# A change to a kernel

A Trainium2 kernel in raw Bass. Each change is traced through the code before it is run; then its result is given, and at the end why.

## The inputs

From the reference program:

~~~python
D_MODEL = 1024
BATCH = 1
SEQ = 256
DEPTH = 1
HEAD_DIM = 64
MIX_WIDTH = D_MODEL
RWKV_WIDTH = MIX_WIDTH // 2
MOBA_WIDTH = MIX_WIDTH - RWKV_WIDTH
RWKV_HEADS = RWKV_WIDTH // HEAD_DIM
MOBA_HEADS = MOBA_WIDTH // HEAD_DIM
DECAY_LORA = max(32, int(round(1.8 * D_MODEL ** 0.5 / 32)) * 32)
AAA_LORA = max(32, int(round(1.8 * D_MODEL ** 0.5 / 32)) * 32)
GATE_LORA = max(32, int(round(0.6 * D_MODEL ** 0.8 / 32)) * 32)
RWKV_LN_EPS = 64e-5
RWKV_PROJ = 3 * RWKV_WIDTH + DECAY_LORA + AAA_LORA + GATE_LORA
MOBA_PROJ = 3 * MOBA_WIDTH
IN_COLS = RWKV_PROJ + MOBA_PROJ
MOBA_BLOCK = 256
MOBA_TOPK = 3
MOBA_QUERY_CHUNK = 16
N_EXPERTS = 32
TOP_K = 4
D_FF = D_MODEL
SWIGLU_LIMIT = 7.0
SWIGLU_ALPHA = 1.702
EXPERT_ROWS = 128
NORM_EPS = 1e-6
N_MIXERS = 2
N_MEM = 256
MEM_HEADS = 4
MEM_HD = 64
SB_HEADS = 12
SB_HD = 64
SB_BLOCK = 128
HG_HEADS = 6
HG_DK = 128
HG_DV = 128
HG_CHUNK = 64
D_FF_2 = 4 * D_MODEL
D_MIX = SB_HEADS * SB_HD + MEM_HEADS * MEM_HD
LN_EPS = 1e-5
def setup_inputs(seed=0):
    out = dict(first_inputs(seed))
    for name, value in second_inputs(seed + 1).items():
        if name != "x":
            out[name + "_2"] = value
    return out
def setup_inputs(seed=0):
    import zlib
    import numpy as np
    out = dict(_drawn_inputs(seed))
    spreads = {}
    factors = {'norm1_g': 3.438,
     'rwkv_w_up': 8.0,
     'rwkv_k_k': 25.269,
     'rwkv_k_a': 3.539,
     'rwkv_ln_g': 18.589,
     'rwkv_ln_b': 45.591,
     'q_norm_g': 8.0,
     'k_norm_g': 8.0,
     'b_router': 30.878,
     'b_gate_up': 62.231,
     'b_down': 64.0,
     'ln_ffn_b_2': 2.782,
     'norm2_g': 4.894}
    for name, (base, spread) in spreads.items():
        noise = np.random.default_rng([zlib.crc32(name.encode()), seed]).standard_normal(out[name].shape)
        drawn = base * np.exp(spread * noise) if base else spread * noise
        out[name] = __import__('jax').numpy.asarray(drawn.astype(out[name].dtype))
    for name, factor in factors.items():
        out[name] = (out[name] * factor).astype(out[name].dtype)
    return out
~~~

## The kernel

This version passes the check below. Parts that the changes do not touch are left out, as marked.

~~~python
from contextlib import ExitStack
import math
import numpy as np
import concourse.bass as bass
from concourse import mybir
F32 = mybir.dt.float32
I32 = mybir.dt.int32
ALU = mybir.AluOpType
ACT = mybir.ActivationFunctionType
AX = mybir.AxisListType
P = 128
D = 1024
T = 256
KT = D // P
TT = T // P
HD = 64
RW = 512
RT = RW // P
LOW, GLOW = 64, 160
LORA = 2 * LOW + GLOW
E_N = 32
FF = 1024
SB_W = 768
FF2 = 4096
BIG = -1.0e30
EXP_HALF = math.exp(-0.5)
ATT_SCALE = HD ** -0.5
ALPHA = 2.0 ** 0.25
CAP = 64
RING = 8
PRO_RING = 4
SLOT = 4096
UNROLL = 4
CHUNKS_E = 12
HALVES = 2 * RING
HALF = SLOT // 2
N_MOE = E_N * CHUNKS_E
TOP_K = 4
N_ITEM = E_N + (T * TOP_K - 1) // CAP + 1
N_PRO = 21
N_POST = 24
LEVELS = [1, 2, 4, 8, 16, 32, 64]
ROW = {}
# ... lines 44 to 48 left out
N_ROWS = _r
ROW2 = {"lnm_g": N_ROWS, "lnm_b": N_ROWS + 8, "lnf_g": N_ROWS + 16, "lnf_b": N_ROWS + 24}
N_ROWS2 = 32
MILESTONES = {
# ... lines 53 to 68 left out
class Chain:
    def __init__(self, eng, sem):
        self.eng, self.sem, self.n = eng, sem, 0
    def add(self, ins):
        self.n += 1
        ins.then_inc(self.sem, 1)
    def wait(self):
        self.eng.wait_ge(self.sem, self.n)
    def link(self, ins):
        self.add(ins)
        self.wait()
def build(nc, a, out):
    ctx = ExitStack()
    with ctx:
        def sb(name, shape, dt=F32):
            return ctx.enter_context(nc.sbuf_tensor(name, shape, dt))
        sems = {}
        def S(name):
            if name not in sems:
                sems[name] = ctx.enter_context(nc.semaphore(name))
            return sems[name]
        passed = {e: 0 for e in MILESTONES}
        def mark(name):
            e = next(e for e in MILESTONES if name in MILESTONES[e])
            assert MILESTONES[e][passed[e]] == name, (e, name)
            passed[e] += 1
            return S(f"{e}_milestones"), 1
        def at(name):
            e = next(e for e in MILESTONES if name in MILESTONES[e])
            return S(f"{e}_milestones"), MILESTONES[e].index(name) + 1
        ring = sb("ring", [P, RING, SLOT])
        ident = sb("ident", [P, P])
        ones = sb("ones", [P, P])
# ... lines 102 to 112 left out
        par = sb("par", [P, N_ROWS + N_ROWS2])
        b_rout = sb("b_rout", [1, E_N])
        w_rout = sb("w_rout", [P, KT, E_N])
        mods = sb("mods", [P, 48])
        sc1 = sb("sc1", [P, KT])
        sc2 = sb("sc2", [P, KT])
        sigc = sb("sigc", [P, KT])
        rstd = sb("rstd", [P, T])
        small = sb("small", [P, 64])
        qmid = sb("qmid", [P, RT * TT])
        fac = sb("fac", [P, RT])
        logit = sb("logit", [P, TT, E_N])
        prob = sb("prob", [P, TT, E_N])
        wt = sb("wt", [P, TT, E_N])
        selm = sb("selm", [P, TT, E_N])
        posm = sb("posm", [P, TT, E_N])
# ... lines 129 to 136 left out
        xT = sb("xT", [P, KT, T])
        hT = sb("hT", [P, KT, T])
        tok = sb("tok", [P, TT, D])
        yT = sb("yT", [P, KT, T])
        work = sb("work", [P, 6560])
        psum = ctx.enter_context(nc.psum_tensor("psum", [P, 8, 512], F32))
        def B(i):
            return psum[:, i, :]
        ws = ring[:, PRO_RING:RING, :].rearrange("p a b -> p (a b)")
        def view(base, off, shape):
            n = int(np.prod(shape))
            v = base[:, off:off + n]
            if len(shape) == 1:
                return v
            names = "abcd"[:len(shape)]
            kw = {names[i]: shape[i] for i in range(len(shape))}
            return v.rearrange(f"p ({' '.join(names)}) -> p {' '.join(names)}", **kw)
        hT_f = hT[:, :, :].rearrange("p a b -> p (a b)")
        tok_f = tok[:, :, :].rearrange("p a b -> p (a b)")
        work_f = work[:, :]
# ... lines 157 to 209 left out
        zs = view(ws, 8192, [2, 3 * P])
        ee = view(ws, 8960, [2, 3 * P])
        sp = view(ws, 9728, [2, 3 * P])
        dd = view(ws, 10496, [2, 3 * P])
        ms = view(ws, 11264, [2, 2, T])
        mpt = view(ws, 12288, [2, 2, T])
        hid = view(ws, 0, [32, T])
        fr = view(ws, 8192, [2, 2, T])
        def bank2(i):
            return B(i).rearrange("p (a b) -> p a b", a=2)
        def chunk_cols(w, c0, n):
            return w[:, c0:c0 + n].rearrange("(k p) n -> p k n", p=P)
        W_IN = [(1536, LORA), (512, 512), (0, 512), (1024, 512), (1824, 512), (2336, 512), (2848, 512)]
        def pro_slot(n):
            return (n + 3) % PRO_RING
        def slot8(s, n=512):
            return ring[:, s, 0:KT * n].rearrange("p (k n) -> p k n", k=KT)
        def moe_slot(m):
            return (m + 2 * PRO_RING) % HALVES
# ... lines 229 to 231 left out
        def _(sp_):
            def load(dst, src, sem):
                nc.sync.dma_start(dst, src).then_inc(sem, 16)
            for n in range(N_PRO):
                if n >= PRO_RING:
                    sp_.wait_ge(S("halves_used"), 2 * (n - PRO_RING + 1))
                s = pro_slot(n)
                if n < 12:
# ... lines 240 to 245 left out
            def moe_src(e, j):
                if j < KT:
                    return a["w_gate_up"][0, e, P * j:P * (j + 1), :]
                return a["w_down"][0, e, 2 * P * (j - KT):2 * P * (j - KT + 1), :].rearrange("(k p) n -> p k n", p=P)
            def moe_src_dyn(e, j):
                if j < KT:
                    return a["w_gate_up"][0, bass.ds(e, 1), P * j:P * (j + 1), :].rearrange("o p n -> p (o n)")
                return a["w_down"][0, bass.ds(e, 1), 2 * P * (j - KT):2 * P * (j - KT + 1), :].rearrange(
                    "o (k p) n -> p (o k) n", p=P)
            def moe_dst(m):
                s, j = moe_slot(m), m % CHUNKS_E
                return rhalf[:, s, :] if j < KT else rhalf[:, s, :].rearrange("p (k n) -> p k n", k=2)
            sp_.wait_ge(S("work_space_free"), 1)
            for m in range(HALVES):
                if m >= 2 * PRO_RING:
                    sp_.wait_ge(S("halves_used"), 2 * (N_PRO - PRO_RING + (m // 2 - PRO_RING) + 1))
                load(moe_dst(m), moe_src(m // CHUNKS_E, m % CHUNKS_E), S(f"moe_in{moe_slot(m)}"))
            sp_.wait_ge(*at("npass_ready"))
            def freed(j, g):
                if j < KT:
                    sp_.wait_ge(S("e_gu"), g * 9 + [1, 2, 3, 4, 5, 6, 9, 9][j])
                else:
                    sp_.wait_ge(S("e_down"), g * 4 + (j - KT + 1))
            def last_of(e):
                return sp_.value_load(last_pass[0:1, bass.ds(e, 1)], min_val=0, max_val=N_ITEM - 2)
# ... lines 271 to 286 left out
            g = last_of(E_N - 1)
            for n in range(N_POST):
                s = n % PRO_RING
                if n < PRO_RING:
                    freed(CHUNKS_E - 2 * PRO_RING + 2 * n + 1, g)
                else:
                    sp_.wait_ge(S("halves_used"), 2 * (N_PRO + n - PRO_RING + 1))
                if n < 5:
                    src, dst = chunk_cols(a["w_in_sb_2"][0], 512 * n, 512), slot8(s)
                elif n == 5:
                    src, dst = chunk_cols(a["w_mem_kv_2"][0], 0, 512), slot8(s)
                elif n < 8:
                    src, dst = chunk_cols(a["w_out_2"][0], 512 * (n - 6), 512), slot8(s)
                elif n < 16:
                    src, dst = chunk_cols(a["w_up_2"][0], 512 * (n - 8), 512), slot8(s)
                else:
                    r0 = 512 * (n - 16)
                    src = a["w_down_2"][0, r0:r0 + 512, :].rearrange("(k p) n -> p k n", p=P)
                    dst = ring[:, s, :].rearrange("p (k n) -> p k n", k=4)
                load(dst, src, S(f"post_in{s}"))
            sp_.wait_ge(S("out_ready_a"), 2)
            sp_.wait_ge(S("out_ready_d"), 2)
            nc.sync.dma_start(out[0].rearrange("(i p) d -> p i d", p=P), tok[:, :, :]).then_inc(S("out_stored"), 16)
            sp_.wait_ge(S("out_stored"), 16)
        @block.gpsimd
        def _(g):
            ch = Chain(g, S("pool_chain"))
            g_ = nc.gpsimd
            g_.memset(prow, 0.0).then_inc(S("prow_zero"), 1)
            ch.link(g_.memset(ident[:, :], 0.0))
# ... lines 317 to 327 left out
            for b in range(2):
                ch.link(g_.memset(praw[b][:, :, 0:1], 0.0))
            ch.wait()
            def select(v, pattern, base, mult, op, fill=0.0):
                ch.link(g_.affine_select(out=v, in_=v, pattern=pattern, base=base, channel_multiplier=mult,
                                        compare_op=op, fill=fill))
# ... lines 334 to 354 left out
            ch.link(g_.memset(lvl0n[:, :].rearrange("p (j x) -> p j x", x=2)[:, :, 0:1], -1.0))
            ch.wait()
            select(alibi[:, 0:P], [[-1, P]], 0, 1, ALU.is_ge, BIG)
            select(alibi[:, P:3 * P], [[-1, T]], P, 1, ALU.is_ge, BIG)
# ... lines 359 to 362 left out
            select(v, [[-2, HD], [0, 1]], -1, 1, ALU.is_equal)
            ch.wait()
            for n, b in enumerate(LEVELS):
                v = lvl[:, n, :].rearrange("p (j x) -> p j x", x=2 * b)[:, :, b:2 * b]
# ... lines 367 to 381 left out
        def _(pe):
            mm = nc.tensor.matmul
            def tr(o, i, n=P):
                return nc.tensor.transpose(o, i, ident[0:n, 0:n])
# ... lines 386 to 401 left out
            def arrived(n):
                pe.wait_ge(S(f"pro_in{pro_slot(n)}"), 16 * (sum(pro_slot(x) == pro_slot(n) for x in range(n + 1))))
# ... lines 404 to 505 left out
            def moba_scores(i):
                for par_ in range(2):
                    b, p0 = [(1, 2), (7, 0)][i % 2][par_], HD * par_
                    mm(B(b)[:, 0:P], qk[p0:p0 + HD, i, 0:P], qk[p0:p0 + HD, 4 + i, 0:P], start=True, stop=True)
                    last = mm(B(b)[:, P:3 * P], qk[p0:p0 + HD, i, P:T], qk[p0:p0 + HD, 4 + i, :],
                              start=True, stop=True)
                last.then_inc(S("moba_s"), 1)
# ... lines 513 to 666 left out
            def gather(g):
                pe.wait_ge(S("e_sel"), g)
                for ti in range(TT):
                    for h in range(2):
                        last = mm(B(0)[CAP * h:CAP * (h + 1), :], sel[:, ti, :],
                                  tok[:, ti, 512 * h:512 * (h + 1)], start=ti == 0, stop=ti == TT - 1)
                last.then_inc(S("e_gather"), 1)
            def turn_x(g):
                pe.wait_ge(S("e_xtm"), g)
                for c in range(4):
                    last = tr(B(0)[:, c * P:(c + 1) * P], x_tm[:, c * P:(c + 1) * P])
                last.then_inc(S("e_xturn"), 1)
            def scatter():
                for c in range(4):
                    for h in range(2):
                        m = 4 * h + c
                        last = mm(bank2(4 + m // 2)[:, m % 2, :], ye[CAP * h:CAP * (h + 1), c * P:(c + 1) * P],
                                  selT[CAP * h:CAP * (h + 1), :], start=False, stop=False,
                                  skip_group_check=True)
                return last
# ... lines 687 to 693 left out
                    def landed(c):
                        m = CHUNKS_E * j + c
                        pe.wait_ge(S(f"moe_in{moe_slot(m)}"), i * (16 * 3) + 16 * (m // HALVES + 1))
# ... lines 697 to 709 left out
                        def gate_up(k, u):
                            w = rhalf[:, slots[k], :]
                            for h in range(2):
                                c0 = FF * u + 512 * h
                                ins = mm(B(1 + u)[CAP * h:CAP * (h + 1), :], xe[:, k % 4, k // 4, :],
                                         w[:, c0:c0 + 512], start=False, stop=k == KT - 1)
                            return ins
# ... lines 717 to 750 left out
            g = pe.snap(pg)
            pe.wait_ge(S("e_ye"), g + 1)
            pe.wait_ge(S("e_selT"), g + 1)
            scatter().then_inc(S("moe_done"), 1)
            def arrived2(n):
                pe.wait_ge(S(f"post_in{n % PRO_RING}"), 16 * (n // PRO_RING + 1))
            pe.wait_ge(S("mem_in"), 16)
            for b in range(4):
                for k in (2 * b, 2 * b + 1):
                    for i in range(TT):
                        last = tr(bank2(b)[:, k % 2, i * P:(i + 1) * P], tok[:, i, k * P:(k + 1) * P])
                last.then_inc(S("mem_turned"), 1)
            pe.wait_ge(S("memT_ready"), 4)
            pe.wait_ge(*at("x3_ready"))
            job = 0
            def lin_bank():
                if job >= 4:
                    pe.wait_ge(S("lin_copied"), job - 3)
                return job % 4
            for n in range(6):
                arrived2(n)
                w = slot8(n % PRO_RING)
                for half in range(2):
# ... lines 774 to 784 left out
                    else:
                        src = memT if n == 5 else xT
                        for jj in range(2):
                            for k in range(KT):
                                c0 = (2 * half + jj) * P
                                last = mm(bank2(b)[:, jj, :], w[:, k, c0:c0 + P], src[:, k, :],
                                          start=k == 0, stop=k == KT - 1)
                    last.then_inc(S("halves_used"), 1)
                    job += 1
            pe.wait_ge(S("lin_copied"), 12)
            def sb_scores(i):
                for par_ in range(2):
                    b, p0 = [(4, 5), (0, 1)][i % 2][par_], HD * par_
                    q, k = sbq[p0:p0 + HD, i, :], sbq[p0:p0 + HD, 6 + i, :]
                    mm(B(b)[:, 0:T], k[:, 0:P], q, start=True, stop=True)
                    last = mm(B(b)[:, T:3 * P], k[:, P:T], q[:, P:T], start=True, stop=True)
                last.then_inc(S("sb_s"), 1)
# ... lines 802 to 843 left out
                    h, p0 = 2 * i + par_, HD * par_
                    for mi in range(2):
                        last = mm(B(2 + i)[p0:p0 + HD, 0:T], vmem[:, mi, h * HD:(h + 1) * HD], mpt[:, par_, mi, :],
                                  start=mi == 0, stop=mi == 1)
                last.then_inc(S("mem_o"), 1)
            pe.wait_ge(S("mem_oc"), 2)
            for n in (6, 7):
                arrived2(n)
                w = slot8(n % PRO_RING)
                for half in range(2):
                    b = 4 + 2 * (n - 6) + half
                    for jj in range(2):
                        for k in range(KT):
                            c0 = (2 * half + jj) * P
                            last = mm(bank2(b)[:, jj, :], w[:, k, c0:c0 + P], yT[:, k, :],
                                      start=k == 0, stop=k == KT - 1)
                    last.then_inc(S("halves_used"), 1)
            def ln_sums(r, src_mean, src_var):
                pe.wait_ge(S("ln_z"), r + 1)
                for k in range(KT):
                    last = mm(B(0)[:, 0:T], ones[:, :], src_mean[:, k, :], start=k == 0, stop=k == KT - 1)
                last.then_inc(S("ln_mean"), 1)
                pe.wait_ge(S("ln_sq"), r + 1)
                for k in range(KT):
                    last = mm(B(1)[:, 0:T], ones[:, :], src_var[:, k, :], start=k == 0, stop=k == KT - 1)
                last.then_inc(S("ln_var"), 1)
            ln_sums(0, xT, hT)
            pe.wait_ge(S("ln_done"), 1)
            job = 0
            for n in range(8, 16):
                arrived2(n)
                w = slot8(n % PRO_RING)
                for half in range(2):
                    if job >= 4:
                        pe.wait_ge(S("up_read"), job - 3)
                    b = job % 4
                    for jj in range(2):
                        for k in range(KT):
                            c0 = (2 * half + jj) * P
                            last = mm(bank2(b)[:, jj, :], w[:, k, c0:c0 + P], xT[:, k, :],
                                      start=k == 0, stop=k == KT - 1)
                    last.then_inc(S("halves_used"), 1)
                    job += 1
            for n in range(16, 24):
                arrived2(n)
                w = ring[:, n % PRO_RING, :].rearrange("p (k n) -> p k n", k=4)
                for kk_ in range(4):
                    k = 4 * (n - 16) + kk_
                    pe.wait_ge(S("up_read"), k // 2 + 1)
                    for m in range(KT):
                        last = mm(bank2(4 + m // 2)[:, m % 2, :], w[:, kk_, m * P:(m + 1) * P], hid[:, k, :],
                                  start=k == 0 and m % 2 == 0, stop=k == 31, skip_group_check=True)
                    if kk_ % 2:
                        last.then_inc(S("halves_used"), 1)
            ln_sums(1, xT, hT)
            pe.wait_ge(S("ln_done"), 2)
            for b in range(4):
                for jj in range(2):
                    for i in range(TT):
                        k = 2 * b + jj
                        last = tr(B(4 + b)[:, (i * 2 + jj) * P:(i * 2 + jj + 1) * P], xT[:, k, i * P:(i + 1) * P])
                last.then_inc(S("out_turned"), 1)
        @block.scalar
        def _(ac):
            ch = Chain(ac, S("act_chain"))
            A = nc.scalar.activation
            def dma(dst, src, sem):
                nc.scalar.dma_start(dst, src).then_inc(sem, 16)
            def rows(name):
                v = a[name]
                v = v[0] if len(v.shape) == 2 else v[0].rearrange("a b -> (a b)")
                return v.rearrange("(r c) -> r c", c=P)
# ... lines 916 to 942 left out
            for n, b in enumerate((4, 6)):
                ac.wait_ge(S("x_turned"), b - 3)
                A(xT[:, 2 * (b - 4):2 * (b - 4) + 2, :], bank2(b), ACT.Copy).then_inc(S("xcopy_a"), 1)
                A(hT[:, 2 * (b - 4):2 * (b - 4) + 2, :], bank2(b), ACT.Square).then_inc(S("xsq_a"), 1)
            ac.wait_ge(*at("par_turned"))
            ch.link(A(par[:, :], B(1)[:, 0:N_ROWS + N_ROWS2], ACT.Copy))
            A(sigc[:, :], par[:, ROW["c"]:ROW["c"] + KT], ACT.Sigmoid).then_inc(*mark("sigc_ready"))
            ac.wait_ge(*at("xss"))
            ac.wait_ge(*at("eps_ready"))
            A(rstd[:, :], B(3)[:, 0:T], ACT.Sqrt, bias=small[:, 0:1], scale=1.0 / D).then_inc(S("rs_ready"), 1)
            for n in range(12):
                ac.wait_ge(S("halves_used"), 2 * n + 2)
                if n >= 2:
                    ac.wait_ge(S("ada_turned"), n - 1)
# ... lines 957 to 963 left out
            def proj_copies(dsts):
                nonlocal job
                for dst in dsts:
                    ac.wait_ge(S("halves_used"), 24 + job + 1)
                    b = 1 + job % 4
                    if dst.shape[0] < P:
# ... lines 970 to 1029 left out
            for i in range(RT):
# ... lines 1031 to 1041 left out
                ac.wait_ge(S("moba_o"), i + 1)
                A(yT[:, 4 + i, :], B(5 + i % 2)[:, 0:T], ACT.Copy).then_inc(S("moba_oc"), 1)
            for gi in range(4):
                c, hh = gi // 2, gi % 2
# ... lines 1046 to 1064 left out
            ac.wait_ge(*at("gn_cent"))
            A(gsq, yT[:, 0:RT, :], ACT.Square).then_inc(*mark("gn_sq"))
            ac.wait_ge(*at("gn_var"))
            for j in range(2):
# ... lines 1069 to 1071 left out
            dma(b_down, a["b_down"][0], S("b_down_in"))
            A(hT[:, :, :], xT[:, :, :], ACT.Square).then_inc(*mark("x2sq"))
            ac.wait_ge(*at("x2ss"))
            A(rstd[:, :], B(0)[:, 0:T], ACT.Sqrt, bias=small[:, 0:1], scale=1.0 / D).then_inc(S("rs_ready"), 1)
            ac.wait_ge(S("xn_ready"), 2)
            for k in range(KT):
# ... lines 1078 to 1089 left out
            def x_out(g):
                ac.wait_ge(S("e_gather"), g)
                A(x_tm, B(0), ACT.Copy).then_inc(S("e_xtm"), 1)
            def xe_out(g):
                ac.wait_ge(S("e_xturn"), g)
                A(xe.rearrange("p c h s -> p (c h s)"), B(0), ACT.Copy).then_inc(S("e_xe"), 1)
# ... lines 1096 to 1101 left out
            with ac.Fori(0, total) as g:
                ac.wait_ge(S("e_gate"), g + 1)
                A(sgm, gt, ACT.Sigmoid, scale=1.702).then_inc(S("e_sig"), 1)
                x_out(g + 2)
                ac.wait_ge(S("e_actturn"), g + 1)
                A(act.rearrange("p c h s -> p (c h s)"), B(3), ACT.Copy).then_inc(S("e_actT"), 1)
                xe_out(g + 2)
                ac.wait_ge(S("e_down"), g * 4 + 4)
                A(ye, B(3), ACT.Copy).then_inc(S("e_ye"), 1)
            dma(tok[:, :, :], a["mem_2"][0].rearrange("(i p) d -> p i d", p=P), S("mem_in"))
            for b in range(4):
                ac.wait_ge(S("mem_turned"), b + 1)
                A(memT[:, 2 * b:2 * b + 2, :], bank2(b), ACT.Copy).then_inc(S("memT_ready"), 1)
            dsts = [sbq[:, 2 * j:2 * j + 2, :] for j in range(6)]
            dsts += [sbv[:, i, 0:512] for i in range(TT)] + [sbv[:, :, 512:SB_W], qm, km, vmem]
            for job, dst in enumerate(dsts):
                ac.wait_ge(S("halves_used"), 2 * N_PRO + job + 1)
                src = B(job % 4) if len(dst.shape) == 2 else bank2(job % 4)
                A(dst, src, ACT.Copy).then_inc(S("lin_copied"), 1)
            def pairv(b0, b1, i):
                return [B(b0)[:, 0:3 * P], B(b1)[:, 0:3 * P]][i]
            for i in range(6):
# ... lines 1124 to 1127 left out
                for par_ in range(2):
                    ch.add(A(zs[:, par_, :], B(b[par_])[:, 0:3 * P], ACT.Copy, scale=ATT_SCALE))
                ch.wait()
                ch.link(A(ee, zs, ACT.Abs))
                ch.link(A(ee, ee, ACT.Exp, scale=-1.0))
                A(ee, ee, ACT.Ln, bias=1.0).then_inc(S("sb_ln"), 1)
                ac.wait_ge(S("sb_d"), i + 1)
                A(dd, dd, ACT.Exp).then_inc(S("sb_w"), 1)
                ac.wait_ge(S("sb_o"), i + 1)
                A(yT[:, i, :], B(2 + i % 2)[:, 0:T], ACT.Copy).then_inc(S("sb_oc"), 1)
            for i in range(2):
                ac.wait_ge(S("mem_m"), i + 1)
                for par_ in range(2):
                    for ti in range(TT):
                        c0 = 16 + ti + 2 * par_
                        last = A(ms[:, par_, ti, :], B(4 + par_)[:, ti * T:(ti + 1) * T], ACT.Exp,
                                 bias=small[:, c0:c0 + 1], scale=ATT_SCALE, accum_out=small[:, c0 + 4:c0 + 5])
                last.then_inc(S("mem_e"), 1)
                ac.wait_ge(S("mem_t"), i + 1)
                for par_ in range(2):
                    last = A(mpt[:, par_, :, :], bank2(6 + par_), ACT.Copy)
                last.then_inc(S("mem_tc"), 1)
                ac.wait_ge(S("mem_o"), i + 1)
                A(yT[:, 6 + i, :], B(2 + i)[:, 0:T], ACT.Copy).then_inc(S("mem_oc"), 1)
            def ln(r):
                ac.wait_ge(S("ln_mean"), r + 1)
                A(rstd[:, :], B(0)[:, 0:T], ACT.Copy, scale=1.0 / D).then_inc(S("ln_meanc"), 1)
                ac.wait_ge(S("ln_cent"), r + 1)
                A(hT[:, :, :], xT[:, :, :], ACT.Square).then_inc(S("ln_sq"), 1)
                ac.wait_ge(S("ln_var"), r + 1)
                A(rstd[:, :], B(1)[:, 0:T], ACT.Sqrt, bias=small[:, 2:3], scale=1.0 / D).then_inc(S("ln_rs"), 1)
                ac.wait_ge(S("ln_scaled"), r + 1)
                g0, b0 = (ROW2["lnm_g"], ROW2["lnm_b"]) if r == 0 else (ROW2["lnf_g"], ROW2["lnf_b"])
                for k in range(KT):
                    last = A(xT[:, k, :], xT[:, k, :], ACT.Identity, bias=par[:, b0 + k:b0 + k + 1],
                             scale=par[:, g0 + k:g0 + k + 1])
                last.then_inc(S("ln_done"), 1)
            ln(0)
            for job in range(16):
                ac.wait_ge(S("halves_used"), 2 * (N_PRO + 8) + job + 1)
                if job >= 2:
                    ac.wait_ge(S("up_read"), job - 1)
                A(fr[:, job % 2, :, :], bank2(job % 4), ACT.Relu).then_inc(S("up_relu"), 1)
            ln(1)
            for b in (0, 2):
                ac.wait_ge(S("out_turned"), b + 1)
                A(tok[:, :, 2 * b * P:(2 * b + 2) * P], B(4 + b).rearrange("p (i x) -> p i x", i=2),
                  ACT.Copy).then_inc(S("out_ready_a"), 1)
        @block.vector
        def _(ve):
            ch = Chain(ve, S("dve_chain"))
            V = nc.vector
            def col(name, m, n=1):
                r = (ROW if name in ROW else ROW2)[name]
                return par[:, r + m:r + m + n]
# ... lines 1183 to 1186 left out
            for n, b in enumerate((5, 7)):
                ve.wait_ge(S("x_turned"), b - 3)
                V.tensor_copy(xT[:, 2 * (b - 4):2 * (b - 4) + 2, :], bank2(b)).then_inc(S("xcopy_d"), 1)
            ve.wait_ge(S("xcopy_d"), 2)
            V.tensor_tensor(hT[:, 2:4, :], xT[:, 2:4, :], xT[:, 2:4, :], ALU.mult)
            V.tensor_tensor(hT[:, 6:8, :], xT[:, 6:8, :], xT[:, 6:8, :], ALU.mult).then_inc(*mark("xsq_d"))
            ve.wait_ge(*at("sigc_ready"))
            V.tensor_tensor(silc, col("c", 0, KT).unsqueeze(2).broadcast_to([P, KT, 32]),
# ... lines 1195 to 1199 left out
            rb = rstd[:, :].unsqueeze(1).broadcast_to([P, KT, T])
            V.tensor_tensor(hT[:, :, :], xT[:, :, :], rb, ALU.mult).then_inc(S("xn_ready"), 1)
            for n in range(12):
                ve.wait_ge(S("ada_turned"), n + 1)
# ... lines 1204 to 1211 left out
            def mix_chunk(pr, dst, mu0, widths, copied):
# ... lines 1213 to 1218 left out
                if full < n:
                    w = widths[-1]
                    ch.add(V.tensor_tensor(k2[0:w, full, :], pr[0:w, full, 0:T], pr[0:w, full, 1:T + 1],
                                           ALU.subtract))
                ch.wait()
                for j, w in enumerate(widths):
                    last = V.scalar_tensor_tensor(out=dst[0:w, j, :], in0=k2[0:w, j, :],
# ... lines 1226 to 1237 left out
            for m in range(RT):
                for c in range(TT):
                    t0 = c * P
                    ch.add(V.tensor_tensor_scan(q_cum[:, m, t0:t0 + P], ones[:, :], sg[:, m, t0:t0 + P], 0.0,
                                                ALU.mult, ALU.add))
            ch.wait()
            qf = q_cum.rearrange("p m (c t) -> p (m c) t", c=TT)
            ch.link(V.tensor_copy(qmid[:, :], qf[:, :, 63]))
# ... lines 1246 to 1264 left out
            def c4(v):
                return v.rearrange("p m (c t) -> p m c t", c=TT)
# ... lines 1267 to 1304 left out
            def b4(v):
                return v.unsqueeze(1).broadcast_to([P, 4, P])
# ... lines 1307 to 1413 left out
            for r in range(n_more):
                ch.add(V.tensor_scalar(cnt[:, r, :], B(3)[0:1, 0:E_N], CAP * (r + 1) + 0.5, None, ALU.is_gt))
            ch.wait()
            for r in range(1, n_more):
                ch.link(V.tensor_tensor(cnt[:, 0, :], cnt[:, 0, :], cnt[:, r, :], ALU.add))
# ... lines 1419 to 1429 left out
            def select(e, p):
                for ti in range(TT):
                    last = V.tensor_scalar(sel[:, ti, :], iota[:, bass.ds(p * CAP, CAP)],
                                           posm[:, ti, bass.ds(e, 1)], None, ALU.is_equal)
                last.then_inc(S("e_sel"), 1)
            def expert_row(e):
                V.tensor_scalar(one_e, ones[0:E_N, 0:CAP], ident[0:E_N, bass.ds(e, 1)], None, ALU.mult)\
                    .then_inc(S("e_one"), 1)
            def select_weighted(e, p):
                for ti in range(TT):
                    last = V.tensor_scalar(selw[:, ti, :, :],
                                           iota[:, bass.ds(p * CAP, CAP)].unsqueeze(1).broadcast_to([P, 2, CAP]),
                                           posm[:, ti, bass.ds(e, 1)], wt[:, ti, bass.ds(e, 1)],
                                           ALU.is_equal, ALU.mult)
                last.then_inc(S("e_selw"), 1)
# ... lines 1445 to 1456 left out
            with ve.Fori(0, total) as g:
# ... lines 1458 to 1461 left out
                ve.wait_ge(S("e_gu"), g * 9 + 7)
                V.tensor_scalar(gt, B(1), 7.0, None, ALU.min).then_inc(S("e_gate"), 1)
                ve.wait_ge(S("e_gu"), g * 9 + 9)
                V.tensor_scalar(ut, B(2), 7.0, -7.0, ALU.min, ALU.max).then_inc(S("e_up"), 1)
# ... lines 1466 to 1476 left out
            ve.wait_ge(S("moe_done"), 1)
            for k in range(KT):
                last = V.scalar_tensor_tensor(out=xT[:, k, :], in0=bank2(4 + k // 2)[:, k % 2, :],
                                              scalar=mods[:, 40 + k:41 + k], in1=xT[:, k, :],
                                              op0=ALU.mult, op1=ALU.add)
            last.then_inc(*mark("x3_ready"))
            for i in range(6):
                b = [(4, 5), (0, 1)][i % 2]
                ve.wait_ge(S("sb_ln"), i + 1)
                if i:
                    ve.wait_ge(S("sb_acc"), i)
                ch.link(V.tensor_scalar(sp, zs, 0.0, None, ALU.max))
                ch.link(V.tensor_tensor(sp, sp, ee, ALU.add))
# ... lines 1490 to 1494 left out
                for par_ in range(2):
                    ch.add(V.tensor_tensor(dd[:, par_, :], zs[:, par_, :], B(6 + par_)[:, 0:3 * P], ALU.subtract))
                ch.wait()
                V.scalar_tensor_tensor(out=dd, in0=dd, scalar=0.0,
                                       in1=sb_neg[:, :].unsqueeze(1).broadcast_to([P, 2, 3 * P]),
                                       op0=ALU.min, op1=ALU.add).then_inc(S("sb_d"), 1)
            for i in range(2):
                ve.wait_ge(S("mem_s"), i + 1)
                for par_ in range(2):
                    ch.add(V.tensor_reduce(small[:, 24 + 2 * par_:26 + 2 * par_], bank2(4 + par_), AX.X, ALU.max))
                ch.wait()
                V.tensor_scalar(small[:, 16:20], small[:, 24:28], -ATT_SCALE, None, ALU.mult).then_inc(S("mem_m"), 1)
                ve.wait_ge(S("mem_e"), i + 1)
                ch.link(V.reciprocal(small[:, 28:32], small[:, 20:24]))
                msv = ms.rearrange("p a b t -> p (a b) t")
                V.tensor_tensor(msv, msv, small[:, 28:32].unsqueeze(2).broadcast_to([P, 4, T]), ALU.mult)\
                    .then_inc(S("mem_p"), 1)
            def ln(r):
                for b in range(4):
                    if r == 0:
                        ve.wait_ge(S("halves_used"), 2 * (N_PRO + 6) + b + 1)
                    else:
                        ve.wait_ge(S("halves_used"), 2 * (N_PRO + N_POST))
                    last = V.scalar_tensor_tensor(out=xT[:, 2 * b:2 * b + 2, :], in0=xT[:, 2 * b:2 * b + 2, :],
                                                  scalar=ALPHA, in1=bank2(4 + b), op0=ALU.mult, op1=ALU.add)
                last.then_inc(S("ln_z"), 1)
                ve.wait_ge(S("ln_meanc"), r + 1)
                ve.wait_ge(S("ln_z"), r + 1)
                V.tensor_tensor(xT[:, :, :], xT[:, :, :], rb, ALU.subtract).then_inc(S("ln_cent"), 1)
                ve.wait_ge(S("ln_rs"), r + 1)
                ch.link(V.reciprocal(rstd[:, :], rstd[:, :]))
                ve.wait_ge(S("ln_cent"), r + 1)
                V.tensor_tensor(xT[:, :, :], xT[:, :, :], rb, ALU.mult).then_inc(S("ln_scaled"), 1)
            ln(0)
            for job in range(16):
                ve.wait_ge(S("up_relu"), job + 1)
                V.tensor_tensor(hid[:, 2 * job:2 * job + 2, :], fr[:, job % 2, :, :], fr[:, job % 2, :, :], ALU.mult)\
                    .then_inc(S("up_read"), 1)
            ln(1)
            for b in (1, 3):
                ve.wait_ge(S("out_turned"), b + 1)
                V.tensor_copy(tok[:, :, 2 * b * P:(2 * b + 2) * P], B(4 + b).rearrange("p (i x) -> p i x", i=2))\
                    .then_inc(S("out_ready_d"), 1)
N_PAR_DMA = 11 + 2 + 4 + 4
_UNUSED = ("w_in_hg_2", "lower_bounds_2", "hg_norm_g_2")
def kernel(**inputs):
    import concourse.bacc as bacc
    from concourse.bass_utils import run_bass_kernel_spmd
    nc = bacc.Bacc("TRN2", target_bir_lowering=False, num_devices=1)
    arrays, aps = {}, {}
    for name, value in inputs.items():
        if name in _UNUSED:
            continue
        v = np.ascontiguousarray(value)
        arrays["in_" + name] = v
        aps[name] = nc.dram_tensor("in_" + name, v.shape, F32, kind="ExternalInput").ap()
    out = nc.dram_tensor("out_0", (1, T, D), F32, kind="ExternalOutput").ap()
    build(nc, aps, out)
    r = run_bass_kernel_spmd(nc, [arrays], core_ids=[0])
    return r.results[0]["out_0"]
~~~

## The check

Each version is built for the chip and then run in the instruction-level simulator with its race detector on. The run must end, and the outputs must be finite and agree with the reference within bounds. A version can fail by a data race, a semaphore race, a deadlock, NaN or inf, wrong values, a read of memory that it has not written, or a refusal by the build. The simulator fills memory that was never written with NaN and refuses most reads of bytes that still belong to an earlier tile.

## Change 1, to the kernel above

~~~diff
--- before.py
+++ after.py
@@ -119,6 +119,9 @@
         sigc = sb("sigc", [P, KT])
         rstd = sb("rstd", [P, T])
         small = sb("small", [P, 64])
+        ln_st = sb("ln_st", [P, TT, 2, 6])
+        ln_mv = sb("ln_mv", [P, TT, 2])
+        ln_r = sb("ln_r", [P, TT])
         qmid = sb("qmid", [P, RT * TT])
         fac = sb("fac", [P, RT])
         logit = sb("logit", [P, TT, E_N])
@@ -213,6 +216,8 @@
         dd = view(ws, 10496, [2, 3 * P])
         ms = view(ws, 11264, [2, 2, T])
         mpt = view(ws, 12288, [2, 2, T])
+        x3t = view(work_f, 0, [TT, D])
+        ln_rows = [view(work_f, 2048 + 1024 * j, [D]) for j in range(4)]
         hid = view(ws, 0, [32, T])
         fr = view(ws, 8192, [2, 2, T])
         def bank2(i):
@@ -290,7 +295,7 @@
                 if n < PRO_RING:
                     freed(CHUNKS_E - 2 * PRO_RING + 2 * n + 1, g)
                 else:
-                    sp_.wait_ge(S("halves_used"), 2 * (N_PRO + n - PRO_RING + 1))
+                    sp_.wait_ge(S("halves_used"), 2 * (N_PRO + n - PRO_RING + 1) + (n == 10))
                 if n < 5:
                     src, dst = chunk_cols(a["w_in_sb_2"][0], 512 * n, 512), slot8(s)
                 elif n == 5:
@@ -304,10 +309,12 @@
                     src = a["w_down_2"][0, r0:r0 + 512, :].rearrange("(k p) n -> p k n", p=P)
                     dst = ring[:, s, :].rearrange("p (k n) -> p k n", k=4)
                 load(dst, src, S(f"post_in{s}"))
-            sp_.wait_ge(S("out_ready_a"), 2)
-            sp_.wait_ge(S("out_ready_d"), 2)
-            nc.sync.dma_start(out[0].rearrange("(i p) d -> p i d", p=P), tok[:, :, :]).then_inc(S("out_stored"), 16)
-            sp_.wait_ge(S("out_stored"), 16)
+            for i in range(TT):
+                for h in range(2):
+                    sp_.wait_ge(S("out_ready"), 2 * i + h + 1)
+                    nc.sync.dma_start(out[0, i * P:(i + 1) * P, 512 * h:512 * (h + 1)],
+                                      tok[:, i, 512 * h:512 * (h + 1)]).then_inc(S("out_stored"), 16)
+            sp_.wait_ge(S("out_stored"), 16 * 4)
         @block.gpsimd
         def _(g):
             ch = Chain(g, S("pool_chain"))
@@ -754,6 +761,13 @@
             scatter().then_inc(S("moe_done"), 1)
             def arrived2(n):
                 pe.wait_ge(S(f"post_in{n % PRO_RING}"), 16 * (n // PRO_RING + 1))
+            pe.wait_ge(*at("x3_ready"))
+            for b in range(4):
+                for jj in range(2):
+                    for i in range(TT):
+                        k = 2 * b + jj
+                        last = tr(B(4 + b)[:, (i * 2 + jj) * P:(i * 2 + jj + 1) * P], xT[:, k, i * P:(i + 1) * P])
+                last.then_inc(S("x3_turned"), 1)
             pe.wait_ge(S("mem_in"), 16)
             for b in range(4):
                 for k in (2 * b, 2 * b + 1):
@@ -761,7 +775,6 @@
                         last = tr(bank2(b)[:, k % 2, i * P:(i + 1) * P], tok[:, i, k * P:(k + 1) * P])
                 last.then_inc(S("mem_turned"), 1)
             pe.wait_ge(S("memT_ready"), 4)
-            pe.wait_ge(*at("x3_ready"))
             job = 0
             def lin_bank():
                 if job >= 4:
@@ -792,6 +805,7 @@
                     last.then_inc(S("halves_used"), 1)
                     job += 1
             pe.wait_ge(S("lin_copied"), 12)
+            pe.wait_ge(S("x3t_ready"), 4)
             def sb_scores(i):
                 for par_ in range(2):
                     b, p0 = [(4, 5), (0, 1)][i % 2][par_], HD * par_
@@ -847,28 +861,25 @@
                                   start=mi == 0, stop=mi == 1)
                 last.then_inc(S("mem_o"), 1)
             pe.wait_ge(S("mem_oc"), 2)
-            for n in (6, 7):
-                arrived2(n)
-                w = slot8(n % PRO_RING)
-                for half in range(2):
-                    b = 4 + 2 * (n - 6) + half
-                    for jj in range(2):
-                        for k in range(KT):
-                            c0 = (2 * half + jj) * P
-                            last = mm(bank2(b)[:, jj, :], w[:, k, c0:c0 + P], yT[:, k, :],
-                                      start=k == 0, stop=k == KT - 1)
+            for i in range(TT):
+                for h in range(2):
+                    if i == 0:
+                        arrived2(6 + h)
+                    w = slot8((6 + h) % PRO_RING)
+                    for k in range(KT):
+                        last = mm(B(4 + 2 * i + h), yT[:, k, i * P:(i + 1) * P], w[:, k, :],
+                                  start=k == 0, stop=k == KT - 1)
                     last.then_inc(S("halves_used"), 1)
-            def ln_sums(r, src_mean, src_var):
-                pe.wait_ge(S("ln_z"), r + 1)
-                for k in range(KT):
-                    last = mm(B(0)[:, 0:T], ones[:, :], src_mean[:, k, :], start=k == 0, stop=k == KT - 1)
-                last.then_inc(S("ln_mean"), 1)
-                pe.wait_ge(S("ln_sq"), r + 1)
-                for k in range(KT):
-                    last = mm(B(1)[:, 0:T], ones[:, :], src_var[:, k, :], start=k == 0, stop=k == KT - 1)
-                last.then_inc(S("ln_var"), 1)
-            ln_sums(0, xT, hT)
-            pe.wait_ge(S("ln_done"), 1)
+            pe.wait_ge(S("ln_xn"), 2)
+            for k in range(KT):
+                last = tr(B(k // 4)[:, (k % 4) * P:(k % 4 + 1) * P], tok[:, 0, k * P:(k + 1) * P])
+            last.then_inc(S("ln_turned"), 1)
+            for k in range(KT):
+                if k % 4 == 0:
+                    pe.wait_ge(S("ln_xn"), 3 + k // 4)
+                last = tr(B(2 + k // 2)[:, (k % 2) * P:(k % 2 + 1) * P], tok[:, 1, k * P:(k + 1) * P])
+                if k % 2 == 1:
+                    last.then_inc(S("ln_turned"), 1)
             job = 0
             for n in range(8, 16):
                 arrived2(n)
@@ -879,30 +890,36 @@
                     b = job % 4
                     for jj in range(2):
                         for k in range(KT):
+                            if job == 0 and jj == 0:
+                                pe.wait_ge(S("x4_d" if k & 2 else "x4_a"), k // 4 * 2 + k % 2 + 1)
                             c0 = (2 * half + jj) * P
                             last = mm(bank2(b)[:, jj, :], w[:, k, c0:c0 + P], xT[:, k, :],
                                       start=k == 0, stop=k == KT - 1)
                     last.then_inc(S("halves_used"), 1)
                     job += 1
-            for n in range(16, 24):
+            def down_piece(n):
+                return ring[:, n % PRO_RING, :].rearrange("p (k n) -> p k n", k=4)
+            for n in range(16, 22):
                 arrived2(n)
-                w = ring[:, n % PRO_RING, :].rearrange("p (k n) -> p k n", k=4)
                 for kk_ in range(4):
                     k = 4 * (n - 16) + kk_
                     pe.wait_ge(S("up_read"), k // 2 + 1)
-                    for m in range(KT):
-                        last = mm(bank2(4 + m // 2)[:, m % 2, :], w[:, kk_, m * P:(m + 1) * P], hid[:, k, :],
-                                  start=k == 0 and m % 2 == 0, stop=k == 31, skip_group_check=True)
+                    for i in range(TT):
+                        for h in range(2):
+                            last = mm(B(4 + 2 * i + h), hid[:, k, i * P:(i + 1) * P],
+                                      down_piece(n)[:, kk_, 512 * h:512 * (h + 1)], start=k == 0, stop=False)
                     if kk_ % 2:
                         last.then_inc(S("halves_used"), 1)
-            ln_sums(1, xT, hT)
-            pe.wait_ge(S("ln_done"), 2)
-            for b in range(4):
-                for jj in range(2):
-                    for i in range(TT):
-                        k = 2 * b + jj
-                        last = tr(B(4 + b)[:, (i * 2 + jj) * P:(i * 2 + jj + 1) * P], xT[:, k, i * P:(i + 1) * P])
-                last.then_inc(S("out_turned"), 1)
+            arrived2(22)
+            arrived2(23)
+            pe.wait_ge(S("up_read"), 16)
+            for i in range(TT):
+                for h in range(2):
+                    for k in range(24, 32):
+                        last = mm(B(4 + 2 * i + h), hid[:, k, i * P:(i + 1) * P],
+                                  down_piece(16 + k // 4)[:, k % 4, 512 * h:512 * (h + 1)],
+                                  start=False, stop=k == 31)
+                    last.then_inc(S("down_done"), 1)
         @block.scalar
         def _(ac):
             ch = Chain(ac, S("act_chain"))
@@ -1112,6 +1129,9 @@
             for b in range(4):
                 ac.wait_ge(S("mem_turned"), b + 1)
                 A(memT[:, 2 * b:2 * b + 2, :], bank2(b), ACT.Copy).then_inc(S("memT_ready"), 1)
+            ac.wait_ge(*at("x3_ready"))
+            for j, key in enumerate(["ln_mix_g_2", "ln_mix_b_2", "ln_ffn_g_2", "ln_ffn_b_2"]):
+                dma(ln_rows[j], a[key][0].partition_broadcast(P), S("ln_rows_in"))
             dsts = [sbq[:, 2 * j:2 * j + 2, :] for j in range(6)]
             dsts += [sbv[:, i, 0:512] for i in range(TT)] + [sbv[:, :, 512:SB_W], qm, km, vmem]
             for job, dst in enumerate(dsts):
@@ -1143,36 +1163,38 @@
                         last = A(ms[:, par_, ti, :], B(4 + par_)[:, ti * T:(ti + 1) * T], ACT.Exp,
                                  bias=small[:, c0:c0 + 1], scale=ATT_SCALE, accum_out=small[:, c0 + 4:c0 + 5])
                 last.then_inc(S("mem_e"), 1)
+                if i == 1:
+                    ch.link(A(small[:, 9:10], small[:, 0:1], ACT.Sqrt))
                 ac.wait_ge(S("mem_t"), i + 1)
                 for par_ in range(2):
                     last = A(mpt[:, par_, :, :], bank2(6 + par_), ACT.Copy)
                 last.then_inc(S("mem_tc"), 1)
                 ac.wait_ge(S("mem_o"), i + 1)
                 A(yT[:, 6 + i, :], B(2 + i)[:, 0:T], ACT.Copy).then_inc(S("mem_oc"), 1)
-            def ln(r):
-                ac.wait_ge(S("ln_mean"), r + 1)
-                A(rstd[:, :], B(0)[:, 0:T], ACT.Copy, scale=1.0 / D).then_inc(S("ln_meanc"), 1)
-                ac.wait_ge(S("ln_cent"), r + 1)
-                A(hT[:, :, :], xT[:, :, :], ACT.Square).then_inc(S("ln_sq"), 1)
-                ac.wait_ge(S("ln_var"), r + 1)
-                A(rstd[:, :], B(1)[:, 0:T], ACT.Sqrt, bias=small[:, 2:3], scale=1.0 / D).then_inc(S("ln_rs"), 1)
-                ac.wait_ge(S("ln_scaled"), r + 1)
-                g0, b0 = (ROW2["lnm_g"], ROW2["lnm_b"]) if r == 0 else (ROW2["lnf_g"], ROW2["lnf_b"])
-                for k in range(KT):
-                    last = A(xT[:, k, :], xT[:, k, :], ACT.Identity, bias=par[:, b0 + k:b0 + k + 1],
-                             scale=par[:, g0 + k:g0 + k + 1])
-                last.then_inc(S("ln_done"), 1)
-            ln(0)
+            def ln_root(n):
+                ac.wait_ge(S("ln_stat"), n + 1)
+                i = n % TT
+                A(ln_r[:, i:i + 1], ln_mv[:, i, 1:2], ACT.Sqrt, bias=small[:, 2:3]).then_inc(S("ln_root"), 1)
+            def x4_out(k, i):
+                g0, b0 = ROW2["lnm_g"] + k, ROW2["lnm_b"] + k
+                src = B(k // 4)[:, (k % 4) * P:(k % 4 + 1) * P] if i == 0 else B(2 + k // 2)[:, (k % 2) * P:(k % 2 + 1) * P]
+                return A(xT[:, k, i * P:(i + 1) * P], src, ACT.Identity,
+                         bias=par[:, b0:b0 + 1], scale=par[:, g0:g0 + 1])
+            ln_root(0)
+            ln_root(1)
+            ac.wait_ge(S("ln_turned"), 1)
+            for k in range(KT):
+                x4_out(k, 0)
+            for k in (0, 1, 4, 5):
+                ac.wait_ge(S("ln_turned"), 2 + k // 2)
+                x4_out(k, 1).then_inc(S("x4_a"), 1)
             for job in range(16):
                 ac.wait_ge(S("halves_used"), 2 * (N_PRO + 8) + job + 1)
                 if job >= 2:
                     ac.wait_ge(S("up_read"), job - 1)
                 A(fr[:, job % 2, :, :], bank2(job % 4), ACT.Relu).then_inc(S("up_relu"), 1)
-            ln(1)
-            for b in (0, 2):
-                ac.wait_ge(S("out_turned"), b + 1)
-                A(tok[:, :, 2 * b * P:(2 * b + 2) * P], B(4 + b).rearrange("p (i x) -> p i x", i=2),
-                  ACT.Copy).then_inc(S("out_ready_a"), 1)
+            ln_root(2)
+            ln_root(3)
         @block.vector
         def _(ve):
             ch = Chain(ve, S("dve_chain"))
@@ -1480,6 +1502,10 @@
                                               scalar=mods[:, 40 + k:41 + k], in1=xT[:, k, :],
                                               op0=ALU.mult, op1=ALU.add)
             last.then_inc(*mark("x3_ready"))
+            for b in range(4):
+                ve.wait_ge(S("x3_turned"), b + 1)
+                V.tensor_scalar(x3t[:, :, 2 * b * P:(2 * b + 2) * P], B(4 + b).rearrange("p (i x) -> p i x", i=2),
+                                ALPHA, None, ALU.mult).then_inc(S("x3t_ready"), 1)
             for i in range(6):
                 b = [(4, 5), (0, 1)][i % 2]
                 ve.wait_ge(S("sb_ln"), i + 1)
@@ -1509,32 +1535,57 @@
                 msv = ms.rearrange("p a b t -> p (a b) t")
                 V.tensor_tensor(msv, msv, small[:, 28:32].unsqueeze(2).broadcast_to([P, 4, T]), ALU.mult)\
                     .then_inc(S("mem_p"), 1)
-            def ln(r):
-                for b in range(4):
-                    if r == 0:
-                        ve.wait_ge(S("halves_used"), 2 * (N_PRO + 6) + b + 1)
-                    else:
-                        ve.wait_ge(S("halves_used"), 2 * (N_PRO + N_POST))
-                    last = V.scalar_tensor_tensor(out=xT[:, 2 * b:2 * b + 2, :], in0=xT[:, 2 * b:2 * b + 2, :],
-                                                  scalar=ALPHA, in1=bank2(4 + b), op0=ALU.mult, op1=ALU.add)
-                last.then_inc(S("ln_z"), 1)
-                ve.wait_ge(S("ln_meanc"), r + 1)
-                ve.wait_ge(S("ln_z"), r + 1)
-                V.tensor_tensor(xT[:, :, :], xT[:, :, :], rb, ALU.subtract).then_inc(S("ln_cent"), 1)
-                ve.wait_ge(S("ln_rs"), r + 1)
-                ch.link(V.reciprocal(rstd[:, :], rstd[:, :]))
-                ve.wait_ge(S("ln_cent"), r + 1)
-                V.tensor_tensor(xT[:, :, :], xT[:, :, :], rb, ALU.mult).then_inc(S("ln_scaled"), 1)
-            ln(0)
+            def half(v, h):
+                return v[:, 512 * h:512 * (h + 1)]
+            def ln_stats(i, h):
+                z = half(tok[:, i, :], h)
+                ch.link(V.tensor_tensor(z, B(4 + 2 * i + h), half(x3t[:, i, :], h), ALU.add))
+                ch.link(V.bn_stats(ln_st[:, i, h, :], z))
+                if h:
+                    V.bn_aggr(ln_mv[:, i, :], ln_st[:, i, :, :].rearrange("p a b -> p (a b)")).then_inc(S("ln_stat"), 1)
+            def ln_inverse(n):
+                i = n % TT
+                ve.wait_ge(S("ln_stat"), n + 1)
+                ve.wait_ge(S("ln_root"), n + 1)
+                ch.link(V.reciprocal(ln_r[:, i:i + 1], ln_r[:, i:i + 1]))
+            ve.wait_ge(S("x3t_ready"), 4)
+            for i in range(TT):
+                for h in range(2):
+                    ve.wait_ge(S("halves_used"), 2 * (N_PRO + 6) + 2 * i + h + 1)
+                    ln_stats(i, h)
+                ln_inverse(i)
+                for h in range(2):
+                    V.tensor_scalar(half(tok[:, i, :], h), half(tok[:, i, :], h), ln_mv[:, i, 0:1], ln_r[:, i:i + 1],
+                                    ALU.subtract, ALU.mult).then_inc(S("ln_xn"), 1)
+            for k in (2, 3, 6, 7):
+                ve.wait_ge(S("ln_turned"), 2 + k // 2)
+                V.tensor_scalar(xT[:, k, P:T], B(2 + k // 2)[:, (k % 2) * P:(k % 2 + 1) * P], col("lnm_g", k),
+                                col("lnm_b", k), ALU.mult, ALU.add).then_inc(S("x4_d"), 1)
+            ve.wait_ge(S("ln_xn"), 4)
+            ve.wait_ge(S("ln_rows_in"), 16 * 4)
+            for i in range(TT):
+                ch.add(V.scalar_tensor_tensor(out=x3t[:, i, :], in0=tok[:, i, :], scalar=ALPHA, in1=ln_rows[0],
+                                              op0=ALU.mult, op1=ALU.mult))
+            ch.wait()
+            for i in range(TT):
+                ch.add(V.scalar_tensor_tensor(out=x3t[:, i, :], in0=ln_rows[1], scalar=ALPHA, in1=x3t[:, i, :],
+                                              op0=ALU.mult, op1=ALU.add))
             for job in range(16):
                 ve.wait_ge(S("up_relu"), job + 1)
                 V.tensor_tensor(hid[:, 2 * job:2 * job + 2, :], fr[:, job % 2, :, :], fr[:, job % 2, :, :], ALU.mult)\
                     .then_inc(S("up_read"), 1)
-            ln(1)
-            for b in (1, 3):
-                ve.wait_ge(S("out_turned"), b + 1)
-                V.tensor_copy(tok[:, :, 2 * b * P:(2 * b + 2) * P], B(4 + b).rearrange("p (i x) -> p i x", i=2))\
-                    .then_inc(S("out_ready_d"), 1)
+            ch.wait()
+            for i in range(TT):
+                for h in range(2):
+                    ve.wait_ge(S("down_done"), 2 * i + h + 1)
+                    ln_stats(i, h)
+                ln_inverse(TT + i)
+                for h in range(2):
+                    z = half(tok[:, i, :], h)
+                    ch.link(V.scalar_tensor_tensor(out=z, in0=z, scalar=ln_mv[:, i, 0:1], in1=half(ln_rows[2], h),
+                                                   op0=ALU.subtract, op1=ALU.mult))
+                    V.scalar_tensor_tensor(out=z, in0=z, scalar=ln_r[:, i:i + 1], in1=half(ln_rows[3], h),
+                                           op0=ALU.mult, op1=ALU.add).then_inc(S("out_ready"), 1)
 N_PAR_DMA = 11 + 2 + 4 + 4
 _UNUSED = ("w_in_hg_2", "lower_bounds_2", "hg_norm_g_2")
 def kernel(**inputs):
~~~

### Trace

1. Hunks in order.
   - Three small SBUF tensors: `ln_st`, `ln_mv`, `ln_r`.
   - `x3t` on `work_f` 0..2047; `ln_rows` on 2048..6143.
   - SP: `+ (n == 10)` on `halves_used`; output as four DMAs on `out_ready`.
   - PE: x3 transposes into banks 4-7 (`x3_turned`); the `x3_ready` wait moves up; wait `x3t_ready`; token-major output projection in banks 4-7; transposes of `tok` into banks 0-5; per-k waits in up job 0; token-major down projection, `down_done`.
   - ACT: four row DMAs, a Sqrt into `small[:, 9:10]`, `ln_root`, `x4_out`.
   - DVE: `x3t`, `bn_stats`/`bn_aggr`, `x4_d`, second residual, final norm.

2. Space and views. New tensors cost 96 + 16 + 8 bytes per partition before padding, so growth is small. `ln_rows[3]` ends at 2048 + 4096 = 6144, below the 6560 of `work`.

3. Are the `work` bytes still in use? `x3t` is written after `x3_turned`, hence after PE's `scatter().then_inc(S("moe_done"), 1)`; row DMAs wait for `x3_ready`, which DVE signals after waiting `moe_done`. ACT's MoE writes end with `e_ye`, which PE waits for before the scatter. Views printed for the later phase (`zs` to `mpt`, `hid`, `fr`) lie in `ws`. The definitions of `sbq`, `sbv`, `qm`, `km`, `vmem`, `memT` are left out; their sizes 3072 + 1536 + 3·512 + 2048 sum to 8192, exactly the gap below `zs` in `ws`, which suggests but does not prove that they avoid `work`. Placement of `last_pass` and `sb_neg` is also left out. No printed line conflicts.

4. x3 transposes. DVE's readers of banks 4-7 end at `x3_ready`, which PE now waits for first. Block (i, jj) goes to columns (2i+jj)·128; DVE reads `"p (i x) -> p i x"` with x = 256, columns 256b.. of `x3t`. Indices agree. Could banks 4, 5 be overwritten by `sb_scores(0)` too early? `pe.wait_ge(S("x3t_ready"), 4)` comes before it. Linear jobs use only banks 0-3. Can the moved wait cause a cycle? DVE needs only `moe_done` for `x3_ready`, which PE has already issued; ACT signals `memT_ready` before its own `x3_ready` wait. No cycle.

5. Row DMAs. Each source is `a[key][0]`, broadcast over 128 partitions into a [P, 1024] view. All four increment `ln_rows_in`, and DVE waits for the full 64, so no partial count is taken as completion; the Trainium skill's DMA page warns that only the full count means landed. The destination is named once per element. Whether the names exist is in left-out lines; `_UNUSED` does not exclude them.

6. Ring counts. N_PRO = 21, so out-projection starts at `halves_used` 54. Order is (i0,h0)=55 piece 6, (i0,h1)=56 piece 7, (i1,h0)=57 piece 6, (i1,h1)=58 piece 7. Load n = 10 overwrites slot 2, piece 6: it waits 2·28 + 1 = 57. Load n = 11 waits 58. Right. n = 20 waits 2·38 = 76, pieces through 16; n = 23 waits 82, through 19. Pieces 22, 23 add no increments, and the one wait on `N_POST` is removed with its block.

7. Out-projection values. `yT[:, k, i*P:(i+1)*P]` is lhsT [feature, token], `w[:, k, :]` is [feature, 512]; one bank each, full 512 fp32. Banks 4-7 were released before `mem_oc` 2: ACT's copies of 6, 7 and exps of 4, 5 come earlier in ACT's stream, DVE's reduce before `mem_m`. `tok` held `mem_2`; PE's reads precede these matmuls.

8. First norm on DVE. `ch.link` separates the add from `bn_stats`, and `bn_stats` from `bn_aggr`; `ln_mv` is covered by `ve.wait_ge(S("ln_stat"), n + 1)`; the reciprocal is linked before its use as pointer scalar. This matters, since the VectorE page of the Trainium skill says a same-engine scalar read can be stale without a semaphore. Each add has one PSUM input and one SBUF input. `bn_aggr` gives variance rather than a sum, matching the dropped `scale=1.0 / D` with eps still in `small[:, 2:3]`. ACT's root for n = 0, 1 waits `ln_stat` 1, 2; DVE waits `ln_root` 1, 2. No circular wait: PE finishes all four projections before waiting on `ln_xn`.

9. Transposes back. Token block 0: banks 0, 1 after `ln_xn` 2. The last readers were ACT in the printed `zs` copies, earlier than `mem_oc`. Block 1: banks 2, 3 (read for `mem_oc`), 4, 5, whose DVE reads ended before `ln_xn` 2. k = 0 waits 3, k = 4 waits 4. `ln_turned`: 1, then 2, 3, 4, 5 after pairs (0,1), (2,3), (4,5), (6,7). ACT k = 4 waits 4, DVE k = 6 waits 5. ACT reads banks 2, 4, DVE 3, 5, so no bank is shared by two engines in flight.

10. Up job 0. k = 0, 1, 4, 5 wait `x4_a` 1..4; k = 2, 3, 6, 7 wait `x4_d` 1..4. Is ACT's token block 0 for k = 2 covered, although only `x4_d` is waited for there? All eight `x4_out(k, 0)` precede the first `x4_a` in ACT's FIFO, and PE waited `x4_a` 1 at k = 0. The same wait frees bank 0 before job 0 writes it, and bank 1 before job 1. Banks 2, 3 are free once `x4_a` 2 and `x4_d` 2 are met.

11. Second residual. DVE waits `ln_xn` 4 and rows, then `x3t = tok·ALPHA·g`, `ch.wait()`, then adds `ALPHA·b`: that is ALPHA times the normed value. A `ch.wait()` follows the hid loop before `x3t` is read. No cycle: ACT and PE need nothing from this part before `up_relu`.

12. Down projection. k = 0 starts each bank 4-7 and k = 31 stops it; one group per bank, so no other `first_mm` clears its bits. Old readers of banks 4, 5 are covered by `x4_a` 4 and `x4_d` 4; banks 6, 7 by `ln_xn` 4, which `tr` at k = 4 waited for. Piece 22: post_in2 needs 16·6 = 96 after loads 2, 6, 10, 14, 18, 22. `up_read` 16 covers hid 24..31. DVE reads bank 4 after `down_done` 1 while PE writes bank 5.

13. Final norm. `tok` is rewritten after PE's transposes, earlier in PE order than `down_done`. ACT `ln_root(2)`, `ln_root(3)` wait `ln_stat` 3, 4; DVE waits `ln_root` 3, 4. Two linked instructions form (z-mean)·g, then times rstd plus b. `out_ready` reaches 1..4, matching SP's waits, and SP waits 64 on stores. DVE later writes other halves only.

14. The added Sqrt reads `small[:, 0:1]`, set for `eps_ready`, and writes column 9; printed late uses are columns 0, 2 and 16..31. Nothing printed reads column 9 afterwards.

15. No fault follows from the printed lines. The riskiest access is the DMA into `ln_rows` over `work`, closed by `ac.wait_ge(*at("x3_ready"))`; what remains uncertain is whether an unseen view in `work` lives past that point. The forecast is a pass.

Verdict before the run: it passes the check (chance of passing: 87 in 100).

### Result

The version passed the check. It also gave the right result on a Trainium2 chip.

## Why change 1 passed

A near version failed with a data race:

~~~text
PsumBankConflict: PSUM bank conflict (core 0): DVE READ(psum) and the earlier PE WRITE(psum) both use PSUM bank 2, partitions 0-31, and nothing orders them: the earlier instruction is PE instruction #3743 and engine DVE is only synchronized with PE instructions through #3741.
Prior Instruction I-3168 :  PE Matmult out=[dt.float32@psum_set+1408:[[4096, 128], [1, 128]]] in=[dt.float32@ident_set:[[128, 128], [1, 128]], dt.float32@tok_set+1408:[[2048, 128], [1, 128]]] start_tensor_calc=True stop_tensor_calc=True is_transpose=True tile_size=(128, 128) tile_position=(0, 0)  update:S[ln_turned]++1
[cut]
~~~

From that version to this one:

~~~diff
--- before.py
+++ after.py
@@ -878,5 +878,5 @@
                 if k % 4 == 0:
                     pe.wait_ge(S("ln_xn"), 3 + k // 4)
-                last = tr(B(2 + k // 4)[:, (k % 4) * P:(k % 4 + 1) * P], tok[:, 1, k * P:(k + 1) * P])
+                last = tr(B(2 + k // 2)[:, (k % 2) * P:(k % 2 + 1) * P], tok[:, 1, k * P:(k + 1) * P])
                 if k % 2 == 1:
                     last.then_inc(S("ln_turned"), 1)
@@ -892,5 +892,5 @@
                         for k in range(KT):
                             if job == 0 and jj == 0:
-                                pe.wait_ge(S("x4_d" if k % 2 else "x4_a"), k // 2 + 1)
+                                pe.wait_ge(S("x4_d" if k & 2 else "x4_a"), k // 4 * 2 + k % 2 + 1)
                             c0 = (2 * half + jj) * P
                             last = mm(bank2(b)[:, jj, :], w[:, k, c0:c0 + P], xT[:, k, :],
@@ -1178,5 +1178,6 @@
             def x4_out(k, i):
                 g0, b0 = ROW2["lnm_g"] + k, ROW2["lnm_b"] + k
-                return A(xT[:, k, i * P:(i + 1) * P], B(2 * i + k // 4)[:, (k % 4) * P:(k % 4 + 1) * P], ACT.Identity,
+                src = B(k // 4)[:, (k % 4) * P:(k % 4 + 1) * P] if i == 0 else B(2 + k // 2)[:, (k % 2) * P:(k % 2 + 1) * P]
+                return A(xT[:, k, i * P:(i + 1) * P], src, ACT.Identity,
                          bias=par[:, b0:b0 + 1], scale=par[:, g0:g0 + 1])
             ln_root(0)
@@ -1185,5 +1186,5 @@
             for k in range(KT):
                 x4_out(k, 0)
-            for k in range(0, KT, 2):
+            for k in (0, 1, 4, 5):
                 ac.wait_ge(S("ln_turned"), 2 + k // 2)
                 x4_out(k, 1).then_inc(S("x4_a"), 1)
@@ -1557,7 +1558,7 @@
                     V.tensor_scalar(half(tok[:, i, :], h), half(tok[:, i, :], h), ln_mv[:, i, 0:1], ln_r[:, i:i + 1],
                                     ALU.subtract, ALU.mult).then_inc(S("ln_xn"), 1)
-            for k in range(1, KT, 2):
+            for k in (2, 3, 6, 7):
                 ve.wait_ge(S("ln_turned"), 2 + k // 2)
-                V.tensor_scalar(xT[:, k, P:T], B(2 + k // 4)[:, (k % 4) * P:(k % 4 + 1) * P], col("lnm_g", k),
+                V.tensor_scalar(xT[:, k, P:T], B(2 + k // 2)[:, (k % 2) * P:(k % 2 + 1) * P], col("lnm_g", k),
                                 col("lnm_b", k), ALU.mult, ALU.add).then_inc(S("x4_d"), 1)
             ve.wait_ge(S("ln_xn"), 4)
~~~

It could most easily have broken where PE turns the second token block while ACT and DVE empty it. `last = tr(B(2 + k // 2)[:, (k % 2) * P:(k % 2 + 1) * P], ...)` gives each pair of k its own bank, 2 to 5. The `ln_turned` increment on the odd k is therefore PE's last write to that bank before its reader starts. ACT takes k = 0, 1, 4, 5 (banks 2, 4) and DVE takes 2, 3, 6, 7 (banks 3, 5).

The near version used `B(2 + k // 4)`, so k = 0 to 3 shared bank 2. The prior instruction writes psum+1408 = 1024 + 384, bank 2, column block 3, from tok+1408: k = 3, PE #3743. DVE was synchronized only through #3741, which is k = 1. Its reader is then likely k = 1 of `range(1, KT, 2)`, released by `ln_turned` 2 while PE went on to k = 2 and 3. The even/odd split also let ACT and DVE read one bank unordered; no run shows that conflict.

The rule is in the message and the Trainium skill's PSUM page: two engines on one bank and quadrant must be ordered, whatever the columns.

PE's later writes to banks 2 to 5 follow the `x4_a` and `x4_d` waits.

The trace in hindsight. The forecast was right. Step 9 decided it: the recount gives `ln_turned` 2, 3, 4, 5 for banks 2, 3, 4, 5, with one reading engine per bank. Step 10's values also recount: `x4_a` 1 to 4 for k = 0, 1, 4, 5 and `x4_d` 1 to 4 for k = 2, 3, 6, 7.

Steps 3 and 5 rested on left-out lines: the views placed in `work` and the names of the row parameters. Step 9's `zs` banks and step 14's earlier uses of column 9 also lie partly in left-out lines. The pass settles these doubts for the simulator, and the right result on the chip agrees. Step 15 named the `work` overlay as riskiest; the near version broke at the banks of step 9.

To carry over. When transposes into PSUM are signalled in small groups and two engines empty them, check that each group fills a bank of its own and that one engine reads that bank, since disjoint columns of one bank still conflict.
